# A change to a kernel

A Trainium2 kernel in Tile. Each change is traced through the code before it is run; then its result is given, and at the end why.

## The inputs

From the reference program:

~~~python
D_MODEL = 1024
BATCH = 1
SEQ = 1024
DEPTH = 2
MIX_W = D_MODEL
SSD_HEAD_DIM = 64
SSD_INNER = MIX_W // 2
SSD_HEADS = SSD_INNER // SSD_HEAD_DIM
SSD_GROUPS = 2
SSD_HPG = SSD_HEADS // SSD_GROUPS
SSD_STATE = 128
SSD_CONV_K = 4
SSD_CHUNK = 256
SSD_CONV_CH = SSD_INNER + 2 * SSD_GROUPS * SSD_STATE
SSD_PROJ_W = SSD_INNER + SSD_CONV_CH + SSD_HEADS
POOL_W = MIX_W // 4
POOL_WINDOWS = (2, 4, 8, 16)
POOL_GROUPS = len(POOL_WINDOWS)
POOL_CH = POOL_W // POOL_GROUPS
ATT_HEAD_DIM = 64
ATT_W = MIX_W - SSD_INNER - POOL_W
ATT_HEADS = ATT_W // ATT_HEAD_DIM
ATT_PATTERNS = ((128, 1), (512, 4), (2048, 16))
ATT_BLOCK = 128
ROT_DIM = ATT_HEAD_DIM // 4
ROPE_THETA = 500000.0
IN_W = SSD_PROJ_W + POOL_W + 3 * ATT_W
FFN_DIM = 2816
FFN_CONV_K = 3
NORM_EPS = 1e-6
kernel_name = "hybrid_ssd_pool_dilated_attn_trunk"
F32 = jnp.float32
_drawn_inputs = setup_inputs
def setup_inputs(seed: int = 0) -> dict:
    key = jax.random.key(seed)
    ks = jax.random.split(key, 24)
    nrm = lambda k, shape, scale: jax.random.normal(k, shape, F32) * scale
    dt = jnp.exp(jax.random.uniform(ks[9], (DEPTH, SSD_HEADS), F32) * (math.log(0.1) - math.log(0.001))
                 + math.log(0.001))
    return {
        "x": nrm(ks[0], (BATCH, SEQ, D_MODEL), 1.0),
        "c": nrm(ks[1], (BATCH, D_MODEL), 1.0),
        "positions": (jax.random.randint(ks[2], (BATCH, 1), 0, 1024, jnp.int32)
                      + jnp.arange(SEQ, dtype=jnp.int32)[None, :]),
        "ada_w": nrm(ks[3], (DEPTH, D_MODEL, 6 * D_MODEL), 0.5 * D_MODEL ** -0.5),
        "ada_b": nrm(ks[4], (DEPTH, 6 * D_MODEL), 0.02),
        "norm1_g": 1.0 + nrm(ks[5], (DEPTH, D_MODEL), 0.02),
        "w_in": nrm(ks[6], (DEPTH, D_MODEL, IN_W), D_MODEL ** -0.5),
        "ssd_conv_w": nrm(ks[7], (DEPTH, SSD_CONV_K, SSD_CONV_CH), SSD_CONV_K ** -0.5),
        "ssd_conv_b": nrm(ks[8], (DEPTH, SSD_CONV_CH), 0.02),
        "ssd_dt_bias": dt + jnp.log(-jnp.expm1(-dt)),
        "ssd_a_log": jnp.log(jax.random.uniform(ks[10], (DEPTH, SSD_HEADS), F32, 1.0, 16.0)),
        "ssd_d": 1.0 + nrm(ks[11], (DEPTH, SSD_HEADS), 0.02),
        "ssd_norm_g": 1.0 + nrm(ks[12], (DEPTH, SSD_INNER), 0.02),
        "pool_w": nrm(ks[13], (DEPTH, POOL_GROUPS, POOL_CH, POOL_CH), POOL_CH ** -0.5),
        "pool_scale": 1.0 + nrm(ks[14], (DEPTH, POOL_W), 0.02),
        "w_out": nrm(ks[15], (DEPTH, MIX_W, D_MODEL), MIX_W ** -0.5),
        "norm2_g": 1.0 + nrm(ks[16], (DEPTH, D_MODEL), 0.02),
        "ffn_up": nrm(ks[17], (DEPTH, D_MODEL, 2 * FFN_DIM), D_MODEL ** -0.5),
        "ffn_conv_w": nrm(ks[18], (DEPTH, FFN_CONV_K, 2 * FFN_DIM), FFN_CONV_K ** -0.5),
        "ffn_conv_b": nrm(ks[19], (DEPTH, 2 * FFN_DIM), 0.02),
        "ffn_down": nrm(ks[20], (DEPTH, FFN_DIM, D_MODEL), FFN_DIM ** -0.5),
        "final_g": 1.0 + nrm(ks[21], (D_MODEL,), 0.02),
    }
def setup_inputs(seed=0):
    import zlib
    import numpy as np
    out = dict(_drawn_inputs(seed))
    spreads = {}
    factors = {'norm1_g': 5.718,
     'ssd_conv_b': 29.745,
     'ssd_d': 64.0,
     'ssd_norm_g': 48.961,
     'pool_scale': 8.0,
     'norm2_g': 6.903,
     'ffn_conv_b': 7.22,
     'final_g': 7.428}
    for name, (base, spread) in spreads.items():
        noise = np.random.default_rng([zlib.crc32(name.encode()), seed]).standard_normal(out[name].shape)
        drawn = base * np.exp(spread * noise) if base else spread * noise
        out[name] = __import__('jax').numpy.asarray(drawn.astype(out[name].dtype))
    for name, factor in factors.items():
        out[name] = (out[name] * factor).astype(out[name].dtype)
    return out
~~~

## The kernel

This version passes the check below. Parts that the changes do not touch are left out, as marked.

~~~python
import math
from contextlib import ExitStack
import concourse.bass as bass
import concourse.tile as tile
from concourse import mybir
from concourse._compat import with_exitstack
F32 = mybir.dt.float32
F32R = mybir.dt.float32r
I32 = mybir.dt.int32
AF = mybir.ActivationFunctionType
ALU = mybir.AluOpType
PSUM = bass.MemoryType.PSUM
T = 1024
D = 1024
L = 2
EPS = 1e-6
NFF = 22
GROUPS = (4, 4, 4, 4, 2, 4)
ORDER = ("a1 A1 B0 a1 A1 C0 a3 A1 a2 A2 X0 A2 a3 A1 a1 X1 A1 a2 b1 z0 b2 s1 A1 B1 A1 b1 s1 b2 s1 A1 s1 b2 z1 "
         "s1 A1 b1 s3 b4 C1 A2 s1 A1 X3 A1 X2 A3 u0 m1 t1 A2 m1 t1 A1 t1 u1 A1 z2 p0 p1 o t1 z3 t2 x q1 t2 y "
         "q3 n1 v0 q3 n1 q1 v1")
START = "x0 x1 c0 h0 w0 S0 S1 C0 R0 R1 H0 X0 M0 c1 h1 w1 C1 H1 N1"
WP4 = 8 * 132
CUTS = ((0, 512, 1024), (0, 512, 1024), (0, 512, 768, 1024))
_COLS = [("n1g", 8), ("n2g", 8), ("adab", 48), ("cw", 32), ("cb", 8), ("sng", 4), ("psc", 2),
         ("dsk", 4), ("dtb", 8), ("alog", 8)]
_OFF = {}
# ... lines 28 to 31 left out
NPAR = _n
CH_B = (4, 8)
CH_C = (5, 9)
CH_XS = (6, 7, 10, 11)
CH_Z = (12, 13, 14, 15)
CH_U = (16, 17)
@with_exitstack
def tile_trunk(ctx, tc, xT_d, c_d, ck_d, adas_d, pos_d, par_d, pff_d, fg_d, adaw_d, win_d, wv_d, poolw_d, wout_d, up_d, down2_d, down_d,
# ... lines 40 to 44 left out
    const = ctx.enter_context(tc.tile_pool(name="const", bufs=1))
    hp = ctx.enter_context(tc.tile_pool(name="hp", bufs=16))
    iop = ctx.enter_context(tc.tile_pool(name="iop", bufs=16))
    p4p = ctx.enter_context(tc.tile_pool(name="p4p", bufs=3))
    p2p = ctx.enter_context(tc.tile_pool(name="p2p", bufs=3))
    rawp = ctx.enter_context(tc.tile_pool(name="rawp", bufs=2))
    whp = ctx.enter_context(tc.tile_pool(name="whp", bufs=4))
    wlp = ctx.enter_context(tc.tile_pool(name="wlp", bufs=4))
    smp = ctx.enter_context(tc.tile_pool(name="smp", bufs=2))
    psA = ctx.enter_context(tc.tile_pool(name="psA", bufs=2, space=PSUM))
    psB = ctx.enter_context(tc.tile_pool(name="psB", bufs=4, space=PSUM))
    drp = ctx.enter_context(tc.tile_pool(name="drp", bufs=1, space=bass.MemoryType.DRAM))
    nosync = mybir.DependencyInfo(mybir.DependencyClass.NoSync, mybir.DependencyReason.DATA)
    def after(ins, dep, info=nosync):
        if dep is not None:
            tc.add_manual_dep(ins.ins, dep.ins.name, info, reason="order of the phases")
        return ins
    def ht(name):
        return hp.tile([128, T], F32R, tag="h", name=name)
    def io(name, dt=F32):
        return iop.tile([128, T], dt, tag="io", name=name)
    def p4(name, dt=F32, n=T):
        return p4p.tile([128, WP4], dt, tag="p4", name=name)[:, 0:n]
    def p2(name, tag, bufs):
        return p2p.tile([128, 512], F32, tag=tag, name=name, bufs=bufs)
    def pa(name):
        return psA.tile([128, T], F32, tag="pa", name=name)
    def pb(name, tag):
        return psB.tile([128, 512], F32, tag=tag, name=name, bufs=2 if tag == "ps" else 1)
    def sm(name, n, tag=None, bufs=None):
        return smp.tile([128, n], F32, tag=tag or name, name=name, bufs=bufs or 1)
    HALF = (slice(0, 512), slice(512, 1024))
    PARTS = [[slice(a, b) for a, b in zip(p, p[1:])] for p in CUTS]
    ident = const.tile([128, 128], F32, name="ident")
    tri = const.tile([128, 128], F32, name="tri")
    ones = const.tile([128, 128], F32, name="ones")
    neg = const.tile([128, 512], F32, name="neg")
    crow = const.tile([128, 40], F32, name="crow")
    fg = const.tile([128, 8], F32, name="fg")
    eps = const.tile([128, 1], F32, name="eps")
    cact = const.tile([128, D], F32, name="cact")
    ccol = const.tile([128, 8], F32, name="ccol")
    par = [const.tile([128, NPAR], F32, name=f"par{l}") for l in range(L)]
    mod = [const.tile([128, 48], F32, name=f"mod{l}") for l in range(L)]
    mod2 = const.tile([128, 8], F32, name="mod2")
    acol = [const.tile([128, 16], F32, name=f"acol{l}") for l in range(L)]
# ... lines 91 to 96 left out
    def P(l, key, i=0, n=1):
        o = _OFF[key] + i
        return par[l][:, o:o + n]
# ... lines 100 to 102 left out
    def ada_col(l, j, take=None):
        for i in range(2):
            r = take("araw") if take else rawp.tile([128, 528], F32, tag="raw", name="araw")[:, 0:512]
            nc.sync.dma_start(r, adaw_d[l, j, :, HALF[i]])
            dve.scalar_tensor_tensor(r, r, 1.0, cact[:, HALF[i]], ALU.mult, ALU.mult,
                                     accum_out=mod[l][:, j:j + 1] if i == 0 else mod2[:, j % 8:j % 8 + 1])
        if j % 8 == 7:
            s = slice(j - 7, j + 1)
            dve.tensor_tensor(mod[l][:, s], mod[l][:, s], mod2, op=ALU.add)
            ada_fin(l, j // 8, 0, 8)
    def ada_fin(l, part, k, n):
        s = slice(part * 8 + k, part * 8 + k + n)
        dve.tensor_tensor(mod[l][:, s], mod[l][:, s], P(l, "adab", part * 8 + k, n), op=ALU.add)
        if part in (1, 4):
            w = (0 if part == 1 else 8) + k
            dve.scalar_tensor_tensor(acol[l][:, w:w + n], mod[l][:, s], 1.0,
                                     P(l, "n1g" if part == 1 else "n2g", k, n), ALU.add, ALU.mult)
    def wcast(raw, n):
        hi = whp.tile([128, 528], F32R, tag="wh", name="whi")
        lo = wlp.tile([128, 528], F32R, tag="wl", name="wlo")
        act.copy(hi[:, 0:n], raw)
        dve.tensor_tensor(lo[:, 0:n], raw, hi[:, 0:n].bitcast(F32), op=ALU.subtract)
        return hi, lo
    def wload(src, n):
        return [wcast(wraw(src[:, i * n:(i + 1) * n], n), n) for i in range(2)]
    def vweights(l):
        return wload(wv_d[l, 0], 528) + wload(wv_d[l, 1], 528)
    def table(dep):
        return after(nc.scalar.preload_act_table_set("natural_log_exp_and_others"), dep)
    def rstd_from(ss_ps, n, out, tmp, tab):
        after(act.activation(out, ss_ps, AF.Ln, bias=eps, scale=1.0 / n), tab)
        act.activation(out, out, AF.Exp, scale=-0.5)
        dve.scalar_tensor_tensor(tmp, out, -0.5 / n, out, ALU.mult, ALU.mult)
        dve.scalar_tensor_tensor(tmp, ss_ps, n * EPS, tmp, ALU.add, ALU.mult)
        dve.scalar_tensor_tensor(out, tmp, 1.5, out, ALU.add, ALU.mult)
    def square_add(acc, t, first, eng=dve):
        if first:
            return act.activation(acc, t, AF.Square)
        sq = p2("sq", "nh", 3)[:, 0:acc.shape[-1]]
        r = act.activation(sq, t, AF.Square)
        eng.tensor_tensor(acc, acc, sq, op=ALU.add)
        return r
    def rstd(acc, n, tab):
        w = acc.shape[-1]
        ps = pb("ssps", "pt")[:, 0:w]
        mm(ps, ones, acc, start=True, stop=True)
        rs = p2("rs", "nr", 2)[:, 0:w]
        rstd_from(ps, n, rs, acc, tab)
        return rs
    def rstd_begin(acc, n, tag, tab):
        nb = acc.shape[-1] // 128
        ps = pa("ssps")[:, 0:512] if tag == "pa" else pb("ssps", tag)
        for b in range(nb):
            mm(ps[:, b:b + 1], acc[:, b * 128:(b + 1) * 128], ones[:, 0:1], start=True, stop=True)
        r, t = sm("rcol", 4, bufs=2), sm("rtmp", 4, bufs=2)
        rstd_from(ps[:, 0:nb], n, r[:, 0:nb], t[:, 0:nb], tab)
        return ps, r, nb
    def rstd_spread(ps, r, nb):
        for b in range(nb):
            spread_last[0] = mm(ps[:, b * 128:(b + 1) * 128], r[:, b:b + 1].to_broadcast([128, 128]), ident, start=True, stop=True)
        return ps[:, 0:nb * 128]
    spread_last = [None]
    def modulate(l, which, k, hs, rs, hi, lo):
        t = p2("ht", "nh", 3)[:, 0:rs.shape[-1]]
        dve.scalar_tensor_tensor(t, x[k][:, hs], acol[l][:, which * 8 + k:which * 8 + k + 1], rs, ALU.mult, ALU.mult)
        j = (24 if which else 0) + k
        shc = mod[l][:, j:j + 1]
        act.activation(hi[k][:, hs], t, AF.Identity, bias=shc)
        dve.scalar_tensor_tensor(lo[k][:, hs], t, shc, hi[k][:, hs].bitcast(F32), ALU.add, ALU.subtract)
    def htiles(name):
        t = [(ht(f"{name}h"), ht(f"{name}l")) for _ in range(8)]
        return [a for a, _ in t], [b for _, b in t]
    def gemm(ps, w, hi, lo, s, kk):
        n = len(w)
        for i in range(n):
            (wh, wl), k = w[i], kk[i]
            mm(ps, wh, hi[k][:, s], start=i == 0, stop=False)
            mm(ps, wh, lo[k][:, s], start=False, stop=False)
            mm(ps, wl, hi[k][:, s], start=False, stop=i == n - 1)
    def cols(hi, lo, n):
        return [(hi[:, k * 128:(k + 1) * 128], lo[:, k * 128:(k + 1) * 128]) for k in range(n)]
    def chunk_w(src):
        return [w for hi, lo in wload(src, 512) for w in cols(hi, lo, 4)]
    def proj_half(w, ps, hi, lo, hf):
        gemm(ps[:, HALF[hf]], w, hi, lo, HALF[hf], range(8))
    def proj(src, hi, lo, name, begun=None):
        if begun:
            w, ps = begun
        else:
            w, ps = chunk_w(src), pa(name)
            proj_half(w, ps, hi, lo, 0)
        proj_half(w, ps, hi, lo, 1)
        return ps
    def wspare(raw, p4s):
        if p4s:
            t = p4("wkeep", F32R)
            hi, lo = t[:, 0:512], t[:, 512:1024]
        else:
            hi, lo = [p2p.tile([128, 512], F32R, tag="th", name="wkeep", bufs=2)[:] for _ in range(2)]
        act.copy(hi, raw)
        dve.tensor_tensor(lo, raw, hi.bitcast(F32), op=ALU.subtract)
        return cols(hi, lo, 4)
    def wraw(src, n):
        raw = rawp.tile([128, 528], F32, tag="raw", name="wraw")
        nc.sync.dma_start(raw[:, 0:n], src)
        return raw[:, 0:n]
    hh = htiles("h1")
    acc = p4("xacc")
    rs, wv0, rss = p4("xrs"), [], []
    scr, shr = [None, None], [None, None]
    def start(t):
# ... lines 214 to 246 left out
        elif i == "C":
# ... lines 248 to 250 left out
            rsb = p2("scr", "th", 2)
            act.copy(rsb[0:1], row[0:1])
            col = pb("sccol", "po")
            for j in range(4):
                mm(col[:, j:j + 1], rsb[0:1, j * 128:(j + 1) * 128], ones[0:1, 0:1], start=True, stop=True)
            act.copy(mod[0][:, 8 + n * 4:12 + n * 4], col[:, 0:4])
            ada_fin(0, 1, n * 4, 4)
        elif i == "R":
            if n == 0:
                rss.extend(rstd_begin(acc[:, HALF[hf]], D, ("pt", "pa")[hf], xtab) for hf in range(2))
            else:
                for hf in range(2):
                    act.copy(rs[:, HALF[hf]], rstd_spread(*rss[hf]))
        elif i == "X":
            for k in ks:
                dve.tensor_tensor(x[k], x[k], rs, op=ALU.mult)
        elif i == "M":
            for k in ks:
                t = p4("xt")
                act.activation(t, x[k], AF.Identity, scale=acol[0][:, k:k + 1], bias=mod[0][:, k:k + 1])
                act.copy(hh[0][k], t)
                last = dve.tensor_tensor(hh[1][k], t, hh[0][k].bitcast(F32), op=ALU.subtract)
        else:
            for k in ks:
                t = p4("xt")
                shc = mod[0][:, k:k + 1]
                dve.scalar_tensor_tensor(t, x[k], acol[0][:, k:k + 1], rs, ALU.mult, ALU.mult)
                act.activation(hh[0][k], t, AF.Identity, bias=shc)
                last = dve.scalar_tensor_tensor(hh[1][k], t, shc, hh[0][k].bitcast(F32), ALU.add, ALU.subtract)
    last = xtab = None
    for t in START.split():
        start(t)
    nc.scalar.dma_start(crow, crow_d)
    posi = smp.tile([128, 64], I32, tag="dtsp", name="posi", bufs=1)
    nc.scalar.dma_start(posi, pos_d)
    trig_d = drp.tile([2, 8, 2, T], F32, name="trig_d")
    rope_d = drp.tile([128, T], F32, name="rope_d")
# ... lines 288 to 291 left out
    x_d = drp.tile([8, 128, T], F32, name="x_d")
    def rope_table(dep):
# ... lines 294 to 296 left out
        rr = sm("angr", 64, tag="rc")
        after(dve.tensor_copy(ang, posi), last)
        dve.tensor_scalar(ang, ang, crow[:, 0:1], None, op0=ALU.mult)
        MAGIC = 1.5 * 2.0 ** 23
        dve.tensor_scalar(kk_, ang, 1.0 / (2 * math.pi), MAGIC, op0=ALU.mult, op1=ALU.add)
        dve.tensor_scalar(kk_, kk_, MAGIC, None, op0=ALU.subtract)
        C1 = 6.28125
        C2 = 0.0019350051879882812
# ... lines 305 to 308 left out
        PI_ = 3.1415925
# ... lines 310 to 318 left out
    def mixer_start(l, hi, lo, wv):
        vs = [io(f"V{i}")[:].rearrange("p (b n) -> p b n", n=256) for i in range(2)]
        return {"l": l, "h": (hi, lo), "w": wv, "V": vs, "dt": sm("dtt", 64)}
    def vproj(st, blocks, tags):
        tiles = []
        for t in tags:
# ... lines 325 to 327 left out
            else:
                tiles.append(pb("vps", t)[:, 0:264])
        hi, lo = st["h"]
        for k in range(8):
# ... lines 332 to 339 left out
        for ps, b in zip(tiles, blocks):
            r = act.copy(st["V"][b // 4][:, b % 4, :], ps[:, 0:256])
            dve.tensor_tensor(st["dt"][:, b * 8:b * 8 + 8], ps[:, 256:264], P(st["l"], "dtb", 0, 8), op=ALU.add)
        return r
    def layer(l, hi, lo, end, st):
# ... lines 345 to 349 left out
        def qkproj(ch):
            ps = proj(win_d[l, ch], hi, lo, f"qk{ch}", st.get(ch))
            q = io(f"qk{ch}")
            act.copy(q, ps)
            qk[ch] = q
        def rope(j):
            R = p4("R")
            at = [(qk[2 * j + i][48:80], 32 * i) for i in range(2)]
            for t, p in at:
                nc.gpsimd.dma_start(R[p:p + 32], t)
                for i in range(2):
                    nc.gpsimd.dma_start(R[64 + p + i:96 + p:2], t[1 - i::2])
            dve.tensor_tensor(R, R, rt, op=ALU.mult)
            dve.tensor_tensor(R[0:64], R[0:64], R[64:128], op=ALU.add)
            for t, p in at:
                nc.gpsimd.dma_start(t, R[p:p + 32])
        if l == 0:
            st = mixer_start(l, hi, lo, wv0)
            rope_table(vproj(st, range(8), ("pa", "pa", "ps", "ps", "pt", "po")))
        rt = io("rt")
        if l == 0:
# ... lines 371 to 379 left out
        if l > 0:
            vproj(st, range(4, 8), ("ps", "ps", "pt", "po"))
        Vr, dtt = st["V"], st["dt"]
        rope(0)
# ... lines 384 to 386 left out
        VX = io("VX")
        vx = VX[:].rearrange("p (r n) -> p r n", r=4)
        v_d = drp.tile([T, 256], F32, name=f"v_d{l}")
# ... lines 390 to 394 left out
        def vdiag(j):
            VY = io("VY")
            vy = VY[:].rearrange("p (i r n) -> p i r n", i=2, r=4)
            for hh in range(2):
                pr = slice(64 * hh, 64 * hh + 64)
                nc.gpsimd.memset(vy[pr, :, :, 64 - 64 * hh:128 - 64 * hh], 0.0)
                for i in range(2):
                    src = v_d[512 * i * (1 - hh):512 * i * (1 - hh) + 256].rearrange("(q r) n -> q r n", r=4)
                    c = (2 * j + hh) * 64
                    nc.scalar.dma_start(vy[pr, i, :, 64 * hh:64 * hh + 64], src[:, :, c:c + 64])
            return vy
# ... lines 406 to 414 left out
        dve.tensor_scalar(u2, u2, -1.0, None, op0=ALU.add)
        dve.tensor_tensor(u1, u1, u2, op=ALU.subtract)
        dve.tensor_tensor(u1, u1, rc, op=ALU.mult)
        dve.tensor_tensor(dtsp, dtsp, u1, op=ALU.add)
# ... lines 419 to 422 left out
        dve.scalar_tensor_tensor(da[:].rearrange("p (b h) -> p b h", h=8), dtsp[:].rearrange("p (b h) -> p b h", h=8),
                                 -1.0, na[:].unsqueeze(1).to_broadcast([128, 8, 8]), ALU.mult, ALU.mult)
        aps = pb("acsps", "pt")
        mm(aps[:, 0:64], tri, da, start=True, stop=True)
        mm(aps[:, 64:128], ones, da, start=True, stop=True)
        acs = sm("acs", 64)
        dve.tensor_copy(acs, aps[:, 0:64])
        cdec = sm("cdec", 64)
        act.activation(cdec, aps[:, 64:128], AF.Exp)
        dts = sm("dts", 64, tag="u1")
        dve.tensor_tensor(dts, aps[:, 64:128], acs, op=ALU.subtract)
        act.activation(dts, dts, AF.Exp)
        acs3 = acs[:].rearrange("p (b h) -> p b h", h=8)
        acs_d = drp.tile([8, 2, 512], F32, name=f"acs_d{l}")
        for hf in range(2):
            tp = pb("acsTp", "pt")
            for c in range(4):
                nc.tensor.transpose(tp[0:8, c * 128:c * 128 + 128], acs3[:, hf * 4 + c, :], ident)
            at = p2("acsT", "th", 2)
            act.copy(at[0:8], tp[0:8])
            nc.gpsimd.dma_start(acs_d[hf * 4:hf * 4 + 4].rearrange("c g (h t) -> (g h) c t", h=4),
                                at[0:8].rearrange("h (c t) -> h c t", c=4))
# ... lines 445 to 447 left out
        def stack(j):
# ... lines 449 to 453 left out
            for h in range(2):
                a, b = rows[h], rows[1 - h]
                act.copy(kk[h][a], k[a])
                act.copy(qq[h][a], q[a])
                act.copy(qq[h][b], q[a])
                dve.tensor_tensor(kk[h][b], k[a], kk[h][a].bitcast(F32), op=ALU.subtract)
                for c in (a, b):
                    dve.tensor_tensor(ql[h][c], q[a], qq[h][c].bitcast(F32), op=ALU.subtract)
            return qq, kk, ql
        def softmax(S, spans, stats, P):
            nm = sm("nm", 4, bufs=3)
            for c, (a, b, m, mx, ls) in enumerate(spans):
                dve.tensor_tensor_reduce(P[:, a:b], S[:, a:b], neg[:, m:m + b - a], 1.0, -3e38, ALU.add, ALU.max, mx)
            nv = nm[:, 0:len(spans)]
            dve.tensor_scalar(nv if len(stats.shape) == 2 else nv.rearrange("p (t h) -> p t h", h=2), stats, -0.125, None,
                              op0=ALU.mult)
            for c, (a, b, m, mx, ls) in enumerate(spans):
                act.activation(P[:, a:b], P[:, a:b], AF.Exp, bias=nm[:, c:c + 1], scale=0.125, accum_out=ls)
        def attention(j):
            qq, kk, ql = stack(j)
            vy = vdiag(j)
            OF, OT, OL = p4("OF", n=WP4), p4("OT", n=WP4), p4("OL", n=WP4)
# ... lines 476 to 481 left out
            for r in range(4):
                S = pb("S", "ps")
                P = p2("P", "pm", 2)
                spans = []
                for t, (o, n) in enumerate(((0, 64), (128, 192))):
                    for hh in range(2):
                        a = o + n * hh
                        mm(S[:, a:a + n], qc[hh][:, t, r, :], kc[hh][:, r, 0:n], start=True, stop=False)
                        mm(S[:, a:a + n], lc[hh][:, t, r, :], kc[hh][:, r, 0:n], start=False, stop=True)
                        spans.append((a, a + n, 256 + 64 * t, of[:, r, t, 128 + hh:129 + hh], of[:, r, t, 130 + hh:131 + hh]))
                softmax(S, spans, of[:, r, :, 128:130], P)
                tp = pb("PTp", "pt")
                for c, b in enumerate((0, 256, 128, 384)):
                    nc.tensor.transpose(tp[:, c * 128:c * 128 + 128], P[:, b:b + 128], ident)
                PT = p2("PT", "pt", 2)
                act.copy(PT, tp)
                O = pb("O", "po")
                mm(O[:, 0:128], PT[:, 0:128], vy[:, 0, r, :], start=True, stop=True)
                mm(O[:, 128:256], PT[:, 128:256], vy[:, 1, r, :], start=True, stop=False)
                for hh in range(2):
                    c = (2 * j + hh) * 64
                    mm(O[:, 128 + 64 * hh:192 + 64 * hh], PT[:, 256 + 128 * hh:384 + 128 * hh], vx[:, r, c:c + 64],
                       start=False, stop=hh == 1)
                act.copy(of[:, r, :, 0:128], O[:, 0:256].rearrange("p (t c) -> p t c", t=2))
                yield
            o_d = drp.tile([T, 132], F32, name=f"o_d{l}{j}")
            for t in range(2):
                nc.scalar.dma_start(o_d[512 * t:512 * t + 512].rearrange("(q r) c -> q r c", r=4), of[:, :, t, :])
            nc.scalar.dma_start(ot, o_d[:].rearrange("(b p) c -> p b c", p=128))
            for i in range(8):
                k0, n = max(i - 1, 0) * 128, min(i + 1, 2) * 128
                qs = slice(i * 128, i * 128 + 128)
                S = pb("S", "ps")
                P = p2("P", "pm", 2)
                spans = []
                for hh in range(2):
                    a = n * hh
                    mm(S[:, a:a + n], qq[hh][:, qs], kk[hh][:, k0:k0 + n], start=True, stop=False)
                    mm(S[:, a:a + n], ql[hh][:, qs], kk[hh][:, k0:k0 + n], start=False, stop=True)
                    spans.append((a, a + n, 256 - n, ol[:, i, 128 + hh:129 + hh], ol[:, i, 130 + hh:131 + hh]))
                softmax(S, spans, ol[:, i, 128:130], P)
                tp = pb("PTp", "pt")
                for c in range(2 * n // 128):
                    nc.tensor.transpose(tp[:, c * 128:c * 128 + 128], P[:, c * 128:c * 128 + 128], ident)
                PT = p2("PT", "pt", 2)
                act.copy(PT[:, 0:2 * n], tp[:, 0:2 * n])
                O = pb("O", "po")
                nb = n // 128
                for hh in range(2):
                    vc = (2 * j + hh) * 64
                    for c in range(nb):
                        b = i - nb + 1 + c
                        mm(O[:, 64 * hh:64 * hh + 64], PT[:, (hh * nb + c) * 128:(hh * nb + c) * 128 + 128],
                           Vr[b // 4][:, b % 4, vc:vc + 64], start=c == 0, stop=c == nb - 1)
                act.copy(ol[:, i, 0:128], O[:, 0:128])
                yield
            M = sm("M", 16).rearrange("p (b h) -> p b h", h=2)
            W = sm("W", 32).rearrange("p (i b h) -> p i b h", i=2, h=2)
            Z = sm("Z", 32).rearrange("p (i b h) -> p i b h", i=2, h=2)
            parts = (ol, ot)
            dve.tensor_tensor(M, ol[:, :, 128:130], ot[:, :, 128:130], op=ALU.max)
            for i, o in enumerate(parts):
                dve.tensor_tensor(W[:, i], o[:, :, 128:130], M, op=ALU.subtract)
            act.activation(W, W, AF.Exp, scale=0.125)
            for i, o in enumerate(parts):
# ... lines 547 to 554 left out
            for hf in range(2):
                bs = slice(4 * hf, 4 * hf + 4)
                dve.tensor_tensor(ol[:, bs, 0:128], ol[:, bs, 0:128], ot[:, bs, 0:128], op=ALU.add)
                tp = pb("oTp", "pt")
                for b in range(4):
                    nc.tensor.transpose(tp[:, b * 128:(b + 1) * 128], ol[:, 4 * hf + b, 0:128], ident)
                act.copy(oT[j][:, HALF[hf]], tp)
        def convsilu(ch, cc, name):
            ps = proj(win_d[l, ch], hi, lo, name)
            acc = io(name)
            act.activation(acc, ps, AF.Identity, bias=cwh[:, 32 + cc:33 + cc], scale=cwh[:, 24 + cc:25 + cc])
            for s in (1, 2, 3):
                w = cwh[:, (3 - s) * 8 + cc:(3 - s) * 8 + cc + 1]
                dve.scalar_tensor_tensor(acc[:, s:T], ps[:, 0:T - s], w, acc[:, s:T], ALU.mult, ALU.add)
            for hf in range(2):
                th = p2("th", "th", 2)
                act.activation(th, acc[:, HALF[hf]], AF.Tanh)
                dve.scalar_tensor_tensor(acc[:, HALF[hf]], th, 1.0, acc[:, HALF[hf]], ALU.add, ALU.mult)
            return acc
        def zsilu(j):
            ps = proj(win_d[l, CH_Z[j]], hi, lo, f"z{j}")
            z = io(f"z{j}")
            for hf in range(2):
                hs = HALF[hf]
                th = p2("th", "th", 2)
                act.activation(th, ps[:, hs], AF.Tanh, scale=0.5)
                dve.scalar_tensor_tensor(z[:, hs], th, 1.0, ps[:, hs], ALU.add, ALU.mult)
            return z
        def ssd_chunk(g, c, Bt, Ct, xs, H):
            cs = slice(c * 128, (c + 1) * 128)
            h4 = slice(g * 4, g * 4 + 4)
            pr = pb("pr", "ps")
            mm(pr[:, 0:128], Bt[:, cs], Ct[:, cs], start=True, stop=True)
            nc.tensor.transpose(pr[:, 128:256], Bt[:, cs], ident)
            for j in range(2):
                nc.tensor.transpose(pr[:, 256 + j * 128:384 + j * 128], xs[j][:, cs], ident)
            cb = smp.tile([128, 256], F32, tag="cb", name="cb", bufs=2)
            dve.tensor_tensor(cb[:, 0:128], pr[:, 0:128], tri, op=ALU.mult)
            act.copy(cb[:, 128:256], pr[:, 128:256])
            xd = smp.tile([128, 2, 4, 64], F32, tag="xd", name="xd", bufs=2)
            p4h = pr[:, 256:512].rearrange("p (h e) -> p h e", h=4)
            dve.tensor_tensor(xd[:, 0], p4h, dt3[:, c, h4].unsqueeze(2).to_broadcast([128, 4, 64]), op=ALU.mult)
            bc = smp.tile([128, 512], F32, tag="bc", name="bc", bufs=2)
            nc.gpsimd.dma_start(bc, acs_d[c, g:g + 1].to_broadcast([128, 512]))
            bc4 = bc[:].rearrange("p (j h n) -> p j h n", j=2, h=2)
            E = p2("E", "nr", 2)
# ... lines 601 to 613 left out
            if c < 7:
                dve.tensor_tensor(xd[:, 1], xd[:, 0], ds3[:, c, h4].unsqueeze(2).to_broadcast([128, 4, 64]), op=ALU.mult)
                st = pb("st", "pt")
                mm(st[:, 0:256], cb[:, 128:256], xd[:, 1].rearrange("p h e -> p (h e)"), start=True, stop=True)
                Hn = smp.tile([128, 256], F32, tag="H", name=f"H{g}", bufs=2)
                if c == 0:
                    act.copy(Hn, st[:, 0:256])
                else:
                    hv = Hn[:].rearrange("p (h e) -> p h e", h=4)
                    dve.tensor_tensor(hv, H[:].rearrange("p (h e) -> p h e", h=4),
                                      cd3[:, c, h4].unsqueeze(2).to_broadcast([128, 4, 64]), op=ALU.mult)
                    dve.tensor_tensor(Hn, Hn, st[:, 0:256], op=ALU.add)
            Yp = pb("Yp", "po")
            for h in range(4):
                p0 = 64 * (h % 2)
                mm(Yp[p0:p0 + 64, (h // 2) * 128:(h // 2) * 128 + 128], xd[:, 0, h, :],
                             Lm[:, h * 128:(h + 1) * 128], start=True, stop=True)
            if c > 0:
                for j in range(2):
                    mm(Yp[:, 256 + j * 128:384 + j * 128], H[:, j * 128:(j + 1) * 128], Ct[:, cs], start=True, stop=True)
            yo = Yp[:, 0:256]
            if c > 0:
# ... lines 636 to 642 left out
        def ssd_norm(g):
            Y = xs[2 * g:2 * g + 2]
            for j in range(2):
                dve.scalar_tensor_tensor(Y[j], Y[j], 0.5, z[g * 2 + j], ALU.mult, ALU.mult)
            for hf in range(2):
                hs = HALF[hf]
                acc = p2("acc", "nr", 2)[:]
                for j in range(2):
                    sq = square_add(acc, Y[j][:, hs], j == 0)
                rs = rstd(acc, 256, table(sq))
                for j in range(2):
                    dve.scalar_tensor_tensor(Y[j][:, hs], Y[j][:, hs], P(l, "sng", g * 2 + j), rs, ALU.mult, ALU.mult)
                yield
        def split(src, h_, l_, halves=(0, 1)):
            for hf in halves:
                act.copy(h_[:, HALF[hf]], src[:, HALF[hf]])
                dve.tensor_tensor(l_[:, HALF[hf]], src[:, HALF[hf]], h_[:, HALF[hf]].bitcast(F32), op=ALU.subtract)
            return h_, l_
        def pool_in(cc):
            ps = proj(win_d[l, CH_U[cc]], hi, lo, f"u{cc}")
            u = io(f"u{cc}")
            act.copy(u, ps)
            return u
        def pool(cc, u):
            s = p4("ps0")
            act.copy(s[:, 0:1], u[:, 0:1])
            dve.tensor_tensor(s[:, 1:T], u[:, 1:T], u[:, 0:T - 1], op=ALU.add)
            def dbl(src, w, p0):
                o = p4("ps1")
                act.copy(o[p0:128, 0:w], src[p0:128, 0:w])
                dve.tensor_tensor(o[p0:128, w:T], src[p0:128, w:T], src[p0:128, 0:T - w], op=ALU.add)
                return o
            if cc == 0:
                res = [(s, 0), (dbl(s, 2, 64), 64)]
            else:
                s = dbl(s, 2, 0)
                s = dbl(s, 4, 0)
                res = [(s, 0), (dbl(s, 8, 64), 64)]
            for gi, (r, p0) in enumerate(res):
                w = (2, 4, 8, 16)[cc * 2 + gi]
                pp = slice(p0, p0 + 64)
                if gi == 0:
                    pd = p4("pd")
                dve.scalar_tensor_tensor(pd[pp], r[pp], 1.0 / w, u[pp], ALU.mult, ALU.subtract)
                e = sm("early", 16)
                dve.tensor_tensor(e[pp], r[pp, 0:16], crow[pp, 8 + cc * 16:24 + cc * 16], op=ALU.mult)
                dve.tensor_tensor(pd[pp, 0:16], e[pp], u[pp, 0:16], op=ALU.subtract)
            h_, l_ = ht("plh"), ht("pll")
            pw = p2("pw", "th", 2)[:, 0:128]
            nc.scalar.dma_start(pw, poolw_d[l, cc])
            for hf in range(2):
                pp_ = pb("plp", "pt")
                mm(pp_, pw, pd[:, HALF[hf]], start=True, stop=True)
                sc = P(l, "psc", cc)
                act.activation(h_[:, HALF[hf]], pp_, AF.Identity, scale=sc)
                dve.scalar_tensor_tensor(l_[:, HALF[hf]], pp_, sc, h_[:, HALF[hf]].bitcast(F32), ALU.mult, ALU.subtract)
            return h_, l_
        todo = [p * 8 + k for p in (2, 4, 3) for k in range(8)] if l == 0 else []
        oT = [None, None]
        Bt, Ct, xs, z, us = [None] * 2, [None] * 2, [None] * 4, [None] * 4, [None] * 2
        def ssd(g):
            H = None
            for c in range(8):
                H = ssd_chunk(g, c, Bt[g], Ct[g], xs[2 * g:2 * g + 2], H)
                yield
        def project(t):
            g, i = int(t[1]), t[0]
            if i == "B":
                Bt[g] = convsilu(CH_B[g], 4 + g, f"B{g}")
            elif i == "C":
                Ct[g] = convsilu(CH_C[g], 6 + g, f"C{g}")
            elif i == "X":
                xs[g] = convsilu(CH_XS[g], g, f"xs{g}")
            elif i == "z":
                z[g] = zsilu(g)
            else:
                us[g] = pool_in(g)
        def take(it, n):
            for _ in range(n):
                next(it, None)
        steps = {"a": attention(0), "b": attention(1), "s": ssd(0), "t": ssd(1), "m": ssd_norm(0), "n": ssd_norm(1)}
        pl, x = [], []
        for t in ORDER.split():
            if t[0] in "BCXzu":
                project(t)
            elif t[0] == "A":
                for _ in range(int(t[1:])):
                    if todo:
                        ada_col(0, todo.pop(0))
            elif t[0] in steps:
                take(steps[t[0]], int(t[1:]))
            elif t == "x":
                for k in range(8):
                    x.append(io(f"xx{l}_{k}"))
                    nc.scalar.dma_start(x[k], x_src[k])
            elif t[0] == "p":
                pl.append(pool(int(t[1]), us[int(t[1])]))
            elif t == "o":
                sp = [split(o, ht("oh"), ht("ol")) for o in oT]
                steps["q"] = accum_group(wout_d[l, 0], pl + sp, 16, l)
            elif t == "y":
                yh = [io("yh", F32R) for _ in range(4)]
                yl = [io("yl", F32R) for _ in range(2)] + [ht("yl") for _ in range(2)]
                for j in range(2):
                    split(xs[j], yh[j], yl[j])
            else:
                for j in (2, 3):
                    split(xs[j], yh[j], yl[j], (int(t[1]),))
        ffn(l, list(zip(yh, yl)), end)
    def ffn(l, ys, end):
        nonlocal x
        xf_d = drp.tile([8, 128, T], F32, name=f"xf_d{l}")
        act_d = [drp.tile([128, T], F32, name=f"act_d{l}_{f}") for f in range(NFF)]
        H0, H1 = HALF
        dsh = sm("dsh", 4)
        dve.tensor_tensor(dsh, mod[l][:, 28:32], mod[l][:, 24:28], op=ALU.subtract)
        acol2 = lambda k: acol[l][:, 8 + k:9 + k]
        sh2 = lambda k: mod[l][:, 24 + k:25 + k]
        ops = {n: [None] * 4 for n in ("B11", "B21", "B22", "T1", "T2", "T3", "T4")}
        ring = [0]
        def wr(name, dt=F32):
            ring[0] += 1
            t = ("pm", "pt", "th", "xd", "bc")[ring[0] % 5]
            return (smp if t in ("xd", "bc") else p2p).tile([128, 512], dt, tag=t, name=name, bufs=2)[:]
        def both(t):
            return t[:, H0], t[:, H1]
        def store(k, hs):
            nc.scalar.dma_start(xf_d[k, :, hs], x[k][:, hs])
        def first_half(k, hs, rs):
            t = x[k][:, hs]
            dve.scalar_tensor_tensor(t, t, acol2(k), rs, ALU.mult, ALU.mult)
            n = "B11" if k < 4 else "B21"
            h_, l_ = ops[n][k % 4] = both(ht(n))
            act.activation(h_, t, AF.Identity, bias=sh2(k))
            dve.scalar_tensor_tensor(l_, t, sh2(k), h_.bitcast(F32), ALU.add, ALU.subtract)
        def hl(h_, l_, raw):
            act.copy(h_, raw)
            dve.tensor_tensor(l_, raw, h_.bitcast(F32), op=ALU.subtract)
        def second_half(hs, rs):
            for k in range(8):
                t = x[k][:, H1]
                dve.scalar_tensor_tensor(t, t, acol2(k), rs, ALU.mult, ALU.mult)
                if k < 4:
                    nc.gpsimd.tensor_tensor(x[k][:, H0], t, x[k][:, H0], op=ALU.subtract)
            t2 = [r[:, h] for r in (p4("T2"), p4("T2")) for h in HALF]
            for j in range(4):
                dve.scalar_tensor_tensor(t2[j], x[j + 4][:, H1], sh2(j + 4), x[j][:, H0], ALU.add, ALU.subtract)
                h24, l24 = ht("T24h"), ht("T24l")
                ops["T2"][j], ops["T4"][j] = zip(both(h24), both(l24))
                hl(*ops["T2"][j], t2[j])
            for j in range(4):
                h13, l13 = io("T13h", F32R), io("T13l", F32R)
                ops["T1"][j], ops["T3"][j] = zip(both(h13), both(l13))
                hl(*ops["T1"][j], x[j][:, H0])
            for j in range(4):
                t12 = x[j][:, H1]
                dve.scalar_tensor_tensor(t12, x[j + 4][:, H1], dsh[:, j:j + 1], t12, ALU.add, ALU.subtract)
                hl(*ops["T3"][j], t12)
            for j in range(4):
                t21 = x[j + 4][:, H0]
                dve.scalar_tensor_tensor(t21, t21, sh2(j + 4), t2[j], ALU.add, ALU.subtract)
                hl(*ops["T4"][j], t21)
            for j in range(4):
                t22 = x[j + 4][:, H1]
                h_, l_ = ops["B22"][j] = both(io("B22", F32R))
                act.activation(h_, t22, AF.Identity, bias=sh2(j + 4))
                dve.scalar_tensor_tensor(l_, t22, sh2(j + 4), h_.bitcast(F32), ALU.add, ALU.subtract)
        def product(ps, raw, name, first, dep=None):
            wh, wl = wcast(raw, 512)
            for k in range(4):
                c = slice(k * 128, k * 128 + 128)
                h_, l_ = ops[name][k]
                after(mm(ps, wh[:, c], h_, start=first and k == 0, stop=False, skip_group_check=not first), dep)
                mm(ps, wh[:, c], l_, start=False, stop=False, skip_group_check=not first)
                mm(ps, wl[:, c], h_, start=False, stop=k == 3, skip_group_check=not first)
        pas = []
        def chain(f):
            if f % 2 == 0:
                pas.append(pa("px"))
            return pas[-1][:, HALF[f % 2]]
        units = {}
        class Unit:
            pass
        def up_w(name, c, i):
            t = wr(name)
            nc.sync.dma_start(t, up_d[l, c, :, HALF[i]])
            return t
        def begin():
            for i, (f, second) in enumerate(((0, 0), (0, 1), (1, 0), (1, 1), (2, 0), (3, 0), (2, 1))):
                raw = wraw(up_d[l, f, :, HALF[second]], 512)
                if not second:
                    units[f] = Unit()
                    units[f].X = chain(f)
                    product(units[f].X, raw, "B11", True, spread_last[0] if i == 2 else None)
                else:
                    units[f].V1 = pb("pv", ("ps", "ps", "po")[f])
                    product(units[f].V1, raw, "B21", True)
            prepare(0)
        gt = nc.gpsimd.tensor_tensor
        def prepare(f):
            u = units.setdefault(f, Unit())
            u.A11, u.S3, u.A22 = up_w("A11", f, 0), up_w("A21", NFF + f, 0), up_w("A22", NFF + f, 1)
            u.S1, u.S2 = wr("S1"), wr("S2")
            gt(u.S1, u.S3, u.A22, op=ALU.add)
            gt(u.S2, u.S1, u.A11, op=ALU.subtract)
            gt(u.S3, u.A11, u.S3, op=ALU.subtract)
        def evict(t, ps):
            with tc.high_priority():
                act.copy(t, ps)
            return t
        def add(t, ps, s):
            with tc.high_priority():
                dve.tensor_tensor(t, ps, s, op=ALU.add)
        def unit(f):
            if f:
                p = units[f - 1]
            if f < NFF:
                if f:
                    prepare(f)
                u = units[f]
                begun = hasattr(u, "X")
                A12, S4 = up_w("A12", f, 1), wr("S4")
                gt(S4, A12, u.S2, op=ALU.subtract)
                u.S4 = S4
                if not begun:
                    u.X = chain(f)
                    product(u.X, u.A11, "B11", True)
                s1 = evict(p2("s1", "nh", 3), u.X)
            if f:
                product(p.X, p.A22, "T4", False)
                evict(p.U[:, H0], p.X)
            if f < NFF:
                product(u.X, u.S2, "T2", False)
                u.U2 = evict(p2("U2", "nr", 2), u.X)
            if f:
                product(p.V, p.S4, "B22", False)
                add(p.G[:, H1], p.V, p.U2)
            if f == NFF:
                return
            u.V = pb("pv", ("pt", "ps", "ps", "pt")[f] if f < 4 else ("ps", "pt")[f % 2])
            if f == 0:
                product(u.V, u.S1, "T1", True)
            product(u.X, u.S3, "T3", False)
            U3 = evict(p2("U3", "nh", 3), u.X)
            if not hasattr(u, "V1"):
                u.V1 = pb("pv", ("ps", "po")[f % 2])
                product(u.V1, A12, "B21", True)
            u.G, u.U = io("G"), io("U")
            add(u.G[:, H0], u.V1, s1)
            if f:
                product(u.V, u.S1, "T1", True)
            add(u.U[:, H1], u.V, U3)
        def conv(t, cc, name):
            acc = p4(name)
            act.activation(acc, t, AF.Identity, bias=pff[:, 132 + cc:133 + cc], scale=pff[:, 88 + cc:89 + cc])
            for s in (1, 2):
                dve.scalar_tensor_tensor(acc[:, s:T], t[:, 0:T - s], pff[:, (2 - s) * 44 + cc:(2 - s) * 44 + cc + 1],
                                         acc[:, s:T], ALU.mult, ALU.add)
            return acc
        pff = sm("pff", 176)
        nc.scalar.dma_start(pff, pff_d[l])
        accum_last(wout_d[l, 1], ys, 16, l, None, PARTS[0], first_half, begin, second_half, store)
        todo = [(0, 40 + k) for k in range(8)] + [(1, p * 8 + k) for p in (1, 0, 2, 4, 3, 5) for k in range(8)] if l == 0 else []
        def ada(n, take=None):
            for _ in range(n):
                if todo:
                    ada_col(*todo.pop(0), take)
        for f in range(NFF + 1):
            unit(f)
            if f:
                p = units.pop(f - 1)
                g = conv(p.G, f - 1, "fg")
                u = conv(p.U, NFF + f - 1, "fu")
                si = act.activation(g, g, AF.Silu)
                dve.tensor_tensor(g, g, u, op=ALU.mult)
                nc.sync.dma_start(act_d[f - 1], g)
            if f > 6 and f % 2:
                ada(1)
        x = []
        for k in range(8):
            x.append(io(f"xd{l}_{k}"))
            nc.scalar.dma_start(x[k], xf_d[k])
        def acts(fs, pool):
            out = []
            for f in fs:
                h_, l_ = pool("ah"), pool("al")
                for hs in HALF:
                    raw = wr("raw")
                    nc.sync.dma_start(raw, act_d[f][:, hs])
                    act.copy(h_[:, hs], raw)
                    dve.tensor_tensor(l_[:, hs], raw, h_[:, hs].bitcast(F32), op=ALU.subtract)
                out.append((h_, l_))
            return out
        f0 = 0
        for g, n in enumerate(GROUPS):
            fs = range(f0, f0 + n)
            f0 += n
            if g == len(GROUPS) - 1:
                accum_last(down_d[l, g - 1], acts(fs, lambda m: io(m, F32R)), 40, l, si, *end)
            else:
                m = acts(fs, ht)
                for i, _ in enumerate(accum_group(down_d[l, g] if n == 4 else down2_d[l], m, 40, l)):
                    ada(1 + (n > 2 and i % 2), wr)
    cnt_ = [0]
    def accum(ps, n, hs, gcol, l):
        dve.scalar_tensor_tensor(x[n][:, hs], ps, mod[l][:, gcol + n:gcol + n + 1], x[n][:, hs],
                                 ALU.mult, ALU.add)
    def acc_ps():
        cnt_[0] += 1
        return pb("dn", ("ps", "ps", "po")[cnt_[0] % 3])
    def wquad(src, n, kept, m=4):
        raw = wraw(src[n], m * 128)
        return wspare(raw, n < 7) if kept and n > 3 else cols(*wcast(raw, m * 128), m)
    def accum_group(src, m, gcol, l):
        mh, ml = zip(*m)
        for n in range(8):
            w = wquad(src, n, False, len(m))
            ps = pa("dq")
            for hs in HALF:
                gemm(ps[:, hs], w, mh, ml, hs, range(len(m)))
            dve.scalar_tensor_tensor(x[n], ps, mod[l][:, gcol + n:gcol + n + 1], x[n], ALU.mult, ALU.add)
            yield
    def accum_last(src, m, gcol, l, dep, parts, then, early, rest=None, store=None):
        mh, ml = zip(*m)
        tab = table(dep)
        w, done = [], None
        for hs in parts:
            acc = p2("acc", "nr", 2)[:, 0:hs.stop - hs.start]
            for n in range(8):
                if not done:
                    w.append(wquad(src, n, True))
                elif early:
                    then(n, *done)
                ps = acc_ps()[:, 0:hs.stop - hs.start]
                gemm(ps, w[n], mh, ml, hs, range(4))
                accum(ps, n, hs, gcol, l)
                if store:
                    store(n, hs)
                square_add(acc, x[n][:, hs], n == 0, nc.gpsimd if rest and n < 7 else dve)
                if done and not early:
                    then(n, *done)
            done = hs, rstd_spread(*rstd_begin(acc, D, "pt", tab))
        if early:
            early()
        if rest:
            rest(*done)
        else:
            for n in range(8):
                then(n, *done)
    def final(k, hs, rs):
        t = x[k][:, hs]
        dve.scalar_tensor_tensor(t, t, fg[:, k:k + 1], rs, ALU.mult, ALU.mult)
        nc.sync.dma_start(out_d[k, :, hs], t)
    st = {}
    for l in range(L):
        if l + 1 < L:
            nxt, nst = [], {}
            def mod1(k, hs, rs):
                if not nxt:
                    nxt.extend(htiles("h1"))
                modulate(l + 1, 0, k, hs, rs, *nxt)
            def first_mixer():
                n = l + 1
                nst.update(mixer_start(n, *nxt, vweights(n)))
                vproj(nst, range(4), ("pa", "pa"))
                for ch in range(2):
                    w = [c for i in range(2) for c in wspare(wraw(win_d[n, ch, :, HALF[i]], 512), ch + i < 2)]
                    nst[ch] = (w, pa("qk0"))
                    proj_half(*nst[ch], *nxt, 0)
                for k in range(8):
                    nc.scalar.dma_start(x_d[k], x[k])
# ... lines 1014 to 1017 left out
_OUT = "out_dram"
def _constants():
# ... lines 1020 to 1029 left out
    for t, w in ((0, 64), (1, 192)):
        q, k = 128 * t + i[:, None], np.arange(w)[None, :]
        c = (q - k <= 128).astype(np.float64) + ((q - k) % 4 == 0)
        fars.append(np.where(q // 32 - k // 32 >= 2, c, 0.0))
    n = np.concatenate([n] + fars, 1)
    m[1, :, 0:512] = np.where(n > 0, 8.0 * np.log(np.maximum(n, 1.0)), -1e30)
# ... lines 1036 to 1043 left out
def layout(i):
# ... lines 1045 to 1052 left out
    o["pos"] = con(np.tile(a["positions"].reshape(16, 64), (8, 1)))
    def col(v, n):
        return v.reshape(n, 128).T
# ... lines 1056 to 1095 left out
def kernel(**inputs):
# ... lines 1097 to 1100 left out
    for name, v in layout(inputs).items():
        arrays[f"in_{name}"] = v
        args.append(nc.dram_tensor(f"in_{name}", v.shape, mybir.dt.from_np(v.dtype), kind="ExternalInput").ap())
    args.append(nc.dram_tensor(_OUT, (8, 128, T), F32, kind="ExternalOutput").ap())
# ... lines 1105 to 1110 left out
~~~

## The check

Each version is built for the chip and then run in the instruction-level simulator with its race detector on. The run must end, and the outputs must be finite and agree with the reference within bounds. A version can fail by a data race, a semaphore race, a deadlock, NaN or inf, wrong values, a read of memory that it has not written, or a refusal by the build. The simulator fills memory that was never written with NaN and refuses most reads of bytes that still belong to an earlier tile. Tile gives a tile its slot at its first write; tiles of one tag take their slots in the order in which the code first writes them, while other ready work may be reordered; a deadlock over slots is found when the kernel is built.

## Change 1, to the kernel above

~~~diff
--- before.py
+++ after.py
@@ -778,7 +778,7 @@
         def hl(h_, l_, raw):
             act.copy(h_, raw)
             dve.tensor_tensor(l_, raw, h_.bitcast(F32), op=ALU.subtract)
-        def second_half(hs, rs):
+        def others(rs):
             for k in range(8):
                 t = x[k][:, H1]
                 dve.scalar_tensor_tensor(t, t, acol2(k), rs, ALU.mult, ALU.mult)
@@ -790,24 +790,34 @@
                 h24, l24 = ht("T24h"), ht("T24l")
                 ops["T2"][j], ops["T4"][j] = zip(both(h24), both(l24))
                 hl(*ops["T2"][j], t2[j])
+            yield "T2"
             for j in range(4):
                 h13, l13 = io("T13h", F32R), io("T13l", F32R)
                 ops["T1"][j], ops["T3"][j] = zip(both(h13), both(l13))
                 hl(*ops["T1"][j], x[j][:, H0])
+            yield "T1"
             for j in range(4):
                 t12 = x[j][:, H1]
                 dve.scalar_tensor_tensor(t12, x[j + 4][:, H1], dsh[:, j:j + 1], t12, ALU.add, ALU.subtract)
                 hl(*ops["T3"][j], t12)
+            yield "T3"
             for j in range(4):
                 t21 = x[j + 4][:, H0]
                 dve.scalar_tensor_tensor(t21, t21, sh2(j + 4), t2[j], ALU.add, ALU.subtract)
                 hl(*ops["T4"][j], t21)
+            yield "T4"
             for j in range(4):
                 t22 = x[j + 4][:, H1]
                 h_, l_ = ops["B22"][j] = both(io("B22", F32R))
                 act.activation(h_, t22, AF.Identity, bias=sh2(j + 4))
                 dve.scalar_tensor_tensor(l_, t22, sh2(j + 4), h_.bitcast(F32), ALU.add, ALU.subtract)
+            yield "B22"
+        steps, made = [], {"B11", "B21"}
+        def second_half(hs, rs):
+            steps.append(others(rs))
         def product(ps, raw, name, first, dep=None):
+            while name not in made:
+                made.add(next(steps[0]))
             wh, wl = wcast(raw, 512)
             for k in range(4):
                 c = slice(k * 128, k * 128 + 128)
@@ -874,6 +884,10 @@
             if f < NFF:
                 product(u.X, u.S2, "T2", False)
                 u.U2 = evict(p2("U2", "nr", 2), u.X)
+            last = f == NFF - 1
+            if last:
+                u.V1 = pb("pv", ("ps", "po")[f % 2])
+                product(u.V1, A12, "B21", True)
             if f:
                 product(p.V, p.S4, "B22", False)
                 add(p.G[:, H1], p.V, p.U2)
@@ -907,7 +921,20 @@
             for _ in range(n):
                 if todo:
                     ada_col(*todo.pop(0), take)
+        def acts(fs, pool):
+            out = []
+            for f in fs:
+                h_, l_ = pool("ah"), pool("al")
+                for hs in HALF:
+                    raw = wr("raw")
+                    nc.sync.dma_start(raw, act_d[f][:, hs])
+                    act.copy(h_[:, hs], raw)
+                    dve.tensor_tensor(l_[:, hs], raw, h_[:, hs].bitcast(F32), op=ALU.subtract)
+                out.append((h_, l_))
+            return out
         for f in range(NFF + 1):
+            if f == NFF:
+                m0 = acts(range(GROUPS[0]), ht)
             unit(f)
             if f:
                 p = units.pop(f - 1)
@@ -922,17 +949,6 @@
         for k in range(8):
             x.append(io(f"xd{l}_{k}"))
             nc.scalar.dma_start(x[k], xf_d[k])
-        def acts(fs, pool):
-            out = []
-            for f in fs:
-                h_, l_ = pool("ah"), pool("al")
-                for hs in HALF:
-                    raw = wr("raw")
-                    nc.sync.dma_start(raw, act_d[f][:, hs])
-                    act.copy(h_[:, hs], raw)
-                    dve.tensor_tensor(l_[:, hs], raw, h_[:, hs].bitcast(F32), op=ALU.subtract)
-                out.append((h_, l_))
-            return out
         f0 = 0
         for g, n in enumerate(GROUPS):
             fs = range(f0, f0 + n)
@@ -940,7 +956,7 @@
             if g == len(GROUPS) - 1:
                 accum_last(down_d[l, g - 1], acts(fs, lambda m: io(m, F32R)), 40, l, si, *end)
             else:
-                m = acts(fs, ht)
+                m = acts(fs, ht) if g else m0
                 for i, _ in enumerate(accum_group(down_d[l, g] if n == 4 else down2_d[l], m, 40, l)):
                     ada(1 + (n > 2 and i % 2), wr)
     cnt_ = [0]
~~~

### Trace

1. The diff in order.
 - `second_half` becomes a generator `others(rs)` with yields after T2, T1, T3, T4 and B22. It touches tags `h`, `io`, `p4`, the PSUM tile `rs` (tag `pt`), and `x`.
 - `steps`, `made` and a new `second_half` that only stores the generator.
 - `product` advances the generator until `name` is in `made`.
 - `unit(21)` forms `V1` (PSUM tag `po`) before the B22 product.
 - `acts` moves above the loop. `m0 = acts(range(4), ht)` is traced before `unit(22)`, using 8 `h` tiles and 8 `wr` tiles.
 - Group 0 takes `m0`.

2. Does the generator exist when first wanted? `accum_last` calls `early()` (that is `begin`) and then `rest(*done)`. `begin` uses only "B11" and "B21", both in `made`, so `steps[0]` is not touched. `second_half` then appends the generator. The first outside name is "T2" in `unit(0)`, after the append. `first_half` has filled `ops["B11"]` and `ops["B21"]` during the second pass, before `begin`.

3. Does request order match yield order, T2, T1, T3, T4, B22? In `unit(0)`: T2, then T1 through `if f == 0`, then T3. X and V1 already exist from `begin`. In `unit(1)`: T4 with `p.A22`, T2 again (made), then B22 with `p.S4`. Each request advances one segment, and each `ops[name]` is filled before `product` reads it. StopIteration cannot occur, because "B22" is yielded and nothing later is new. The body after T3 is finished inside `unit(1)`, well before `x = []` rebinds the list.

4. Is `rs` still intact when it is read late? It is the tile from `rstd_begin(acc, D, "pt", tab)`, and tag `pt` has one buffer. The only readers are the eight scalings in the T2 segment. Between the append and that segment, `unit(0)` writes A12, S4 and `s1`; none is PSUM tag `pt`. The next `pt` tile is `u.V = pb("pv", ("pt", ...)[0])`, first written by the T1 product, after the T2 segment. The new tile waits for the readers of `rs`.

5. Tag `p4`, three buffers. `T2` takes two, and `t2[j]` is read again in the T4 segment. The next `p4` tiles are `conv`'s "fg" and "fu", traced after `unit(1)`. T4 ran inside `unit(1)`, so the reads of t2 stand before them and do not depend on them. The kept weights (`wkeep`, n = 4, 5, 6) have their last reads in `accum_last`. No cycle arises.

6. Tag `io`, 16 buffers, is where the order really changes: G and U of unit 0 are now written before B22. By count:
 - x holds 8, and the y tiles (6) are finished after `accum_last`. T13h and T13l take 8, giving 16.
 - The T3 segment makes the last access to x[0..3], through `t12` and `hl`. Four slots come free.
 - G0 and U0 are first written after the T3 product: 14 live, 2 free.
 - In `unit(1)`, B22[0] and B22[1] take those two. Their two reads are the last accesses to x[4] and x[5], since T4 has already overwritten and split the H0 halves. Those slots serve B22[2] and B22[3].
 - x[6] and x[7] are released by B22[2] and B22[3], and then G1 and U1 use them: 8 + 4 + 4 = 16.

 Could G0 wait on something that waits on G0? It needs x[0..3], whose last accessors are the `store` DMAs and the T2, T1 and T3 segments; none reads G or U. B22[2] needs only B22[0] or B22[1] to be formed, not the B22 product. The count is full but never stuck. A fixed rotation would not have served the earlier order either (T13 would land on live x slots), and the scheduler allocates from a free pool.

7. Is `x` changed by someone between the segments? `store` copies x to `xf_d` in program order before the append, and the scaling of H1 stays behind those reads through Tile's tracking. `ada_col` begins at f = 7, so `mod[l]` columns 24..31, `acol` and `dsh` are unchanged while the generator runs. The segments keep their internal order, so the values are the same as before.

8. Early V1 at f = 21: `("ps", "po")[1]` is `po`, one buffer. Its previous holder is unit 19's V1, read in unit 19. Unit 20's V and V1 are on `ps`, and unit 21's V is on `pt`. So `po` is free. `A12` is loaded above in the same call, and the later `hasattr(u, "V1")` skips a second product. `u.V1` is then read by `add(u.G[:, H0], u.V1, s1)`; `s1` sits in a three-buffer `nh` tag, whose later tile in this unit is U3. `last` is local to `unit`, and for f = 22 it is never set because that is inside `f < NFF`, or is False; either way no `A12` is wanted. The product is a whole start-to-stop group in its own bank.

9. `m0` and tag `h`, 16 buffers. B11 and B21 hold 8, T24h and T24l hold 8. The last read of B11 is unit 21's X product; of B21, unit 21's V1 product. Both are traced before `acts`, so ah and al (8 tiles) take those slots. T2's last read is in unit 21; T4's is in unit 22, and it keeps its 8 slots. Group 1's 8 tiles come after unit 22. There is no tile of `h` in unit 22, so no order inversion.

10. `m0` and the `wr` ring, five tags of two. Call unit 21's tiles n+1 to n+7: A11, S3, A22, S1, S2, A12, S4. The raws are n+8 to n+15. A22 and S4 are still wanted by unit 22.
 - A22's tag also gets n+8 and n+13. n+8 takes the other slot (unit 20's S2, done). n+13 follows once n+8 has been split into ah and al, which need only the B11 slots.
 - S4's tag gets n+12, in place of S3, whose T3 product is traced in unit 21.
 - The other tags hold S1, S2, A11 and A12, all last read in unit 21.

 Even if n+13 had to wait for A22, unit 22 makes no `wr` tile, so its products can be scheduled ahead. No hold closes on itself.

11. Does `m0` read written DRAM? `act_d[0..3]` are stored at f = 1..4 by `nc.sync.dma_start(act_d[f - 1], g)`, long before f = 22. Issue order on one queue would not order a read after a write, as the Trainium skill's DMA page says; these are Tile-tracked tiles, so a semaphore wait does it. `acts` closes over `wr` and `act_d`, both defined. Group 0 has n = 4, matching `range(GROUPS[0])`, and `f0 += n` still advances for g = 0.

12. New operands: none of a new kind. The gpsimd subtract stays on SBUF tiles; DVE has one PSUM input at a time. No SBUF total changes. The left-out lines of `start`, `attention` and the like lie outside these tags' use in `ffn`.

13. Weighing: values are the same, and every moved write has its readers after it. The riskiest new access is the B22 `io` tiles now following G0 and U0 in a full pool; it is closed by T3 freeing x[0..3] and `t22 = x[j + 4][:, H1]` freeing the rest one by one. The forecast is that the version passes, with slot deadlock as the remaining doubt.

Verdict before the run: it passes the check (chance of passing: 87 in 100).

### Result

The version passed the check. It also gave the right result on a Trainium2 chip.

## Why change 1 passed

A near version read memory that it had not written, or went out of bounds:

~~~text
RuntimeError: Attempt to read data for sbuf tensor T13h_4512 (id: 682) accessed memory that's potentially conflicting with
  - xs2_2836 (line 65, id: 420)
~~~

From that version to this one:

~~~diff
--- before.py
+++ after.py
@@ -791,20 +791,20 @@
                 ops["T2"][j], ops["T4"][j] = zip(both(h24), both(l24))
                 hl(*ops["T2"][j], t2[j])
-            yield
+            yield "T2"
             for j in range(4):
                 h13, l13 = io("T13h", F32R), io("T13l", F32R)
                 ops["T1"][j], ops["T3"][j] = zip(both(h13), both(l13))
                 hl(*ops["T1"][j], x[j][:, H0])
-            yield
+            yield "T1"
             for j in range(4):
                 t12 = x[j][:, H1]
                 dve.scalar_tensor_tensor(t12, x[j + 4][:, H1], dsh[:, j:j + 1], t12, ALU.add, ALU.subtract)
                 hl(*ops["T3"][j], t12)
-            yield
+            yield "T3"
             for j in range(4):
                 t21 = x[j + 4][:, H0]
                 dve.scalar_tensor_tensor(t21, t21, sh2(j + 4), t2[j], ALU.add, ALU.subtract)
                 hl(*ops["T4"][j], t21)
-            yield
+            yield "T4"
             for j in range(4):
                 t22 = x[j + 4][:, H1]
@@ -812,10 +812,11 @@
                 act.activation(h_, t22, AF.Identity, bias=sh2(j + 4))
                 dve.scalar_tensor_tensor(l_, t22, sh2(j + 4), h_.bitcast(F32), ALU.add, ALU.subtract)
-        steps = []
+            yield "B22"
+        steps, made = [], {"B11", "B21"}
         def second_half(hs, rs):
             steps.append(others(rs))
         def product(ps, raw, name, first, dep=None):
-            while not ops[name][3]:
-                next(steps[0], None)
+            while name not in made:
+                made.add(next(steps[0]))
             wh, wl = wcast(raw, 512)
             for k in range(4):
~~~

The weakest place is the lazy generator: a product must not read an operand half before its segment has written it. In the T1 segment, `ops["T1"][j], ops["T3"][j] = zip(both(h13), both(l13))` fills the T3 list with views of H1, but `hl(*ops["T1"][j], x[j][:, H0])` writes only H0; T2 and T4 pair up likewise. This version is kept right by `while name not in made` with `made.add(next(steps[0]))`: apart from "B11" and "B21", which `first_half` has written before `begin`, a name enters `made` only at its yield, after the last write of its operands. The requests run T2, T1, T3 in `unit(0)` and T4, B22 in `unit(1)`, matching the yields.

The near version tested `while not ops[name][3]`. For "T3" that entry was already a tuple after the T1 segment, so the generator did not advance and `product(u.X, u.S3, "T3", False)` was issued with H1 unwritten. The tile already had its slot from the H0 write, so H1 still belonged to the earlier `io` tile: the message names T13h against xs2. The message prints no instruction; by the code, that T3 product in `unit(0)` is the only read of T13h's H1 half that is traced before the half is written. T4 had the same hole through T24h and T24l (not run that far). The rule comes from the code, and the message fits it: a filled list of views does not mean written bytes.

The trace in hindsight. The forecast was right. Step 3 decided it: one request per segment, in yield order, so every operand is written before its product. It did not mention that T3's list is filled a segment before its data, the hole the near version shows. Step 8 hedges that `last` at f = 22 "is never set because that is inside `f < NFF`, or is False"; that first half is false, since the assignment stands at the outer indent and gives False. The other counts recompute: 16 `io` tiles at 8 + 4 + 4, 16 `h` tiles, 7 ring tiles per unit and 8 raws, `po` last held by unit 19's V1. Step 6's aside on a fixed rotation was not needed. The pass settles its doubt about a slot deadlock.

To carry over. When eager writes become a generator advanced on demand, check that the readiness test marks written data, not the creation of a view, above all where two operands are halves of one tile written in different segments.
